# A change to a kernel

A Trainium2 kernel in Tile. Each change is traced through the code before it is run; then its result is given, and at the end why.

## The inputs

From the reference program:

~~~python
D_MODEL = 1024
BATCH = 1
SEQ = 2048
DEPTH = 1
N_MIXERS = 2
D_RNN = 1280
LRU_BLOCKS = 16
LRU_BLOCK_W = D_RNN // LRU_BLOCKS
CONV_W = 4
LRU_C = 8.0
N_HEADS = 16
N_KV_HEADS = 4
HEAD_DIM = 64
GROUP = N_HEADS // N_KV_HEADS
WINDOW = 128
ATT_BLOCK = WINDOW
Q_DIM = N_HEADS * HEAD_DIM
KV_DIM = N_KV_HEADS * HEAD_DIM
QKV_DIM = Q_DIM + 2 * KV_DIM
N_GROUPS = 4
EXPERTS_PER_GROUP = 8
N_EXPERTS = N_GROUPS * EXPERTS_PER_GROUP
TOP_K = 2
D_EXPERT = 512
MOE_BLOCK = 128
ALPHA = (2 * DEPTH) ** 0.25
BETA = (8 * DEPTH) ** -0.25
LN_EPS = 1e-5
N_REC_LAYERS = (DEPTH + N_MIXERS - 1) // N_MIXERS
N_ATT_LAYERS = DEPTH // N_MIXERS
kernel_name = 'hybrid_rglru_swa_sink_alibi_hmoe'
~~~

The reference program's inputs, by name, type and shape:

~~~text
x: float32 [1, 2048, 1024]
rec_w_in: float32 [1, 1024, 2560]
rec_conv_w: float32 [1, 4, 1280]
rec_conv_b: float32 [1, 1280]
rec_w_r: float32 [1, 16, 80, 80]
rec_b_r: float32 [1, 1280]
rec_w_i: float32 [1, 16, 80, 80]
rec_b_i: float32 [1, 1280]
rec_lambda: float32 [1, 1280]
rec_w_out: float32 [1, 1280, 1024]
att_w_qkv: float32 [0, 1024, 1536]
att_sinks: float32 [0, 16]
att_w_o: float32 [0, 1024, 1024]
moe_w_group: float32 [1, 1024, 4]
moe_b_group: float32 [1, 4]
moe_w_expert: float32 [1, 1024, 32]
moe_b_expert: float32 [1, 32]
moe_w1: float32 [1, 32, 1024, 512]
moe_w3: float32 [1, 32, 1024, 512]
moe_w2: float32 [1, 32, 512, 1024]
ln_g: float32 [1, 2, 1024]
ln_b: float32 [1, 2, 1024]
~~~

## The kernel

This version passes the check below. Parts that the changes do not touch are left out, as marked.

~~~python
from contextlib import ExitStack
import concourse.bass as bass
import concourse.tile as tile
from concourse import mybir
from concourse.masks import make_identity
F32 = mybir.dt.float32
F16 = mybir.dt.float16
I32 = mybir.dt.int32
U32 = mybir.dt.uint32
AF = mybir.ActivationFunctionType
OP = mybir.AluOpType
AX = mybir.AxisListType
PSUM = bass.MemoryType.PSUM
P = 128
S = 2048
D = 1024
KD = D // P
# ... lines 18 to 24 stand in the diff
WS = 64.0
C_LRU = 8.0
NE = 32
NG = 4
EG = 8
# ... lines 30 to 36 stand in the diff
STATIC = 2
CAPS = [176, 176, 224, 192, 184, 176, 168, 164, 160, 160, 156, 152, 152, 148, 148, 144, 140, 140, 136, 136,
        128, 128, 128, 126, 124, 120, 120, 120, 120, 116, 112, 112]
ORDER = [0, 1] + [r for i in range(15) for r in (2 + i, 17 + i)]
TAIL = [11, 14, 16, 18, 20, 21, 23, 24, 25, 27, 28, 29, 30, 31, 32, 33]
RING, RAWS = 10, 4
NOV = 64
PASSES = ((0, 0), (0, 1), (1, 0))
def sides(j):
    lo = (P * j) // BW * BW
    hi = -(-(P * (j + 1)) // BW) * BW
    out = []
    if lo < P * j:
        out.append((j - 1, lo - P * (j - 1), P))
    if hi > P * (j + 1):
        out.append((j + 1, 0, hi - P * (j + 1)))
    return out
NSIDE = [sum(b - a for _, a, b in sides(j)) for j in range(NT)]
WIDE = [j for j in range(NT) if 3 * NSIDE[j] > P]
# ... lines 56 to 58 left out
def dve(n):
    return 0.07 + n / 960
def act(n):
    return 0.05 + n / 1140
class K:
    pass
class Buf:
    def __init__(b, tag):
        b.tag, b.left, b.taken, b.free = tag, 0, False, 0.0
class Plan:
    LAT = {"PE": 0.25, "ACT": 0.2, "DVE": 0.2, "SP": 1.0, "POOL": 1.0, "-": 0.0}
    PRE = {"SP": 0.65, "POOL": 1.6}
# ... lines 71 to 75 left out
        s.slots, s.ops, s.last = slots, [], {}
    def op(s, eng, us, emit, after=(), behind=(), dma=0.0, uses=(), want=1e9, table=None, kind=None):
        o = Plan.Op()
        o.eng, o.us, o.emit, o.dma, o.want, o.table = eng, us, emit, dma, want, table
        o.after, o.behind, o.uses = list(after), list(behind), list(uses)
        if kind:
            if kind in s.last:
                o.behind.append(s.last[kind])
            s.last[kind] = o
        for b in o.uses:
            b.left += 1
        o.next, o.start, o.end, o.i = [], None, None, len(s.ops)
        for a in o.after + o.behind:
            a.next.append(o)
        s.ops.append(o)
        return o
    def ready(s, o, free):
# ... lines 93 to 97 left out
        for a in o.after:
            if a.end is None:
                return None
            t = max(t, a.end + (0.02 if a.eng == o.eng and not a.dma else s.LAT[a.eng]))
# ... lines 102 to 110 left out
    def run(s):
        for o in reversed(s.ops):
            for n in o.next:
                w = n.want - o.us
                if o in n.after:
                    w -= s.LAT[o.eng] + (o.dma + s.PRE[o.eng] if o.dma else 0.0)
                o.want = min(o.want, w)
        wait = {e: sorted((o for o in s.ops if o.eng == e), key=lambda o: (o.want, o.i)) for e in s.LAT}
        idle = dict.fromkeys(s.LAT, 0.0)
        free = {t: [0.0] * n for t, n in s.slots.items()}
        order, dma, table = [], 0.0, None
        while any(wait.values()):
            best = None
            for e in wait:
                top = None
                for o in wait[e][:80]:
                    if top and top[0] <= idle[e] and o.want > top[1]:
                        break
                    t = s.ready(o, free)
# ... lines 130 to 132 left out
                    if o.dma:
                        t = max(t, dma - s.AHEAD)
                    w = o.want
                    if o.table and not (table and table in o.table):
# ... lines 137 to 141 left out
            if not best:
                for e in wait:
                    cv = lambda o: o.emit.__qualname__.replace("<locals>.","")+o.eng+str(round(o.want)) + str([(n, c.cell_contents) for n, c in zip(o.emit.__code__.co_freevars, o.emit.__closure__ or ()) if isinstance(c.cell_contents, int)])
                    print("STUCK", e, [(cv(o), round(o.want), [(b.tag, [cv(x) for x in s.ops if x.uses.count(free[b.tag][0]) and x.start is None]) for b in o.uses if not b.taken and not isinstance(free[b.tag][0], float)], [cv(a) for a in o.after if a.end is None], [cv(a) for a in o.behind if a.start is None]) for o in wait[e][:6]])
# ... lines 146 to 148 left out
            if o.table and not (table and table in o.table):
                table = o.table[0]
                t += s.SWITCH
            o.end = idle[o.eng] = t + o.us
            if o.dma:
                dma = o.end = max(dma, o.end + s.PRE[o.eng]) + o.dma
# ... lines 155 to 163 left out
            order.append(o)
        for o in sorted(order, key=lambda o: (o.start, o.i)):
            o.emit()
def plan_setup(tc, io, k, cst):
# ... lines 168 to 170 left out
    k.identh = t([P, P], F16, "identh")
    k.iota32 = t([P, NE], F32, "iota32")
    k.dif = t([P, P], F32, "dif")
    k.before = t([P, P], F16, "before")
    k.earlier = t([NE, NE], F32, "earlier")
    k.ones = t([P, P], F16, "ones")
    k.rows = t([P, NTOK, 2, 4], I32, "rows")
    k.dest = t([P, NTOK, 2], I32, "dest")
    k.ex = t([P, NTOK, 2], F32, "ex")
    k.msum = t([P, NTOK + 1, NE], F16, "msum")
    empty = t([P, 32, 4], I32, "empty")
    k.wrt = t([P, KD, 40], F32, "wrt")
# ... lines 183 to 186 left out
    k.steps = t([P, NTOK], F32, "steps")
# ... lines 188 to 193 left out
    k.turnof = t([P, NE], F16, "turnof")
    k.vals = t([NE, 2], F16, "vals")
    k.R_ = t([NE, NE], F16, "R_")
    kinds = sorted({(w, n) for cap in CAPS for _, w, n in units(cap)})
    part = t([P, len(kinds), 3], F32, "part")
    k.part = {key: part[:, i, 0:2] for i, key in enumerate(kinds)}
    def pool():
# ... lines 201 to 206 left out
        iota(k.steps, [[P, NTOK]], 0, 0)
        for v, x in ((k.zero, 0.0), (k.ones, 1.0), (k.rows, 0), (k.msum[:, 0], 0.0), (empty, 0), (empty[:, :, 1], 2 * S)):
            nc.gpsimd.memset(v, x)
        for j in range(2):
            nc.gpsimd.iota(k.rows[:, :, j, 0], pattern=[[P, NTOK]], base=0, channel_multiplier=1)
            nc.gpsimd.iota(k.rows[:, :, j, 1], pattern=[[2 * P, NTOK]], base=j, channel_multiplier=2)
# ... lines 213 to 222 left out
    def vector():
        nc.vector.tensor_copy(k.identh, k.ident)
        nc.vector.tensor_scalar(k.before, k.dif, 0.0, None, op0=OP.is_gt)
        nc.vector.tensor_scalar(k.earlier, k.dif[:NE, :NE], 0.0, None, op0=OP.is_lt)
        for b, i in ((k.bonus_row, k.iota32[:NE]), (k.bonus_col, k.pcol[:NE])):
            nc.vector.tensor_scalar(b, i, -1.0, float(STATIC), op0=OP.mult, op1=OP.add)
            nc.vector.tensor_scalar(b, b, 0.0, 2.0 * S, op0=OP.max, op1=OP.mult)
        for i, (w, n) in enumerate(kinds):
            if n < w:
                pc, sl = k.part[w, n], part[:, i, 2:3]
                nc.vector.scalar_tensor_tensor(sl, pc[:, 0:1], float(-w), k.pcol, op0=OP.mult, op1=OP.add)
                nc.vector.tensor_scalar(sl, sl, float(n), 2.0 * S * P / w, op0=OP.is_ge, op1=OP.mult)
                nc.vector.tensor_add(pc[:, 1:2], pc[:, 1:2], sl)
    def tables():
        tv = k.table.rearrange("(p a b) w -> p a (b w)", p=P, b=32)
        nc.sync.dma_start(tv, empty.rearrange("p b w -> p (b w)")[:, None, :].to_broadcast([P, tv.shape[1], P]))
    def router():
        nc.sync.dma_start(k.wrt, io["w_rt"])
        row = io["b_rt"]
        nc.sync.dma_start(k.brt, bass.AP(tensor=row.tensor, offset=row.offset, ap=[[0, P], [1, 40]]))
    a = plan.op("POOL", 12.0, pool, want=0.0)
    b = plan.op("DVE", 4.0, vector, [a], want=100.0)
    k.tables = plan.op("SP", 0.5, tables, [a], dma=4.0, want=120.0)
    k.router = plan.op("SP", 1.0, router, dma=0.5, want=110.0)
    k.set_up = [a, b]
    k.cleared = []
    for i in range(16):
        def clear(i=i):
            n = 2 * S // 16
            nc.sync.dma_start(k.ybuf[i * n:(i + 1) * n].rearrange("(p r) (b c) -> p (r b) c", p=P, c=P),
                              k.zero[:, None, :].to_broadcast([P, n * D // P // P, P]))
        k.cleared.append(plan.op("SP", 0.5, clear, [a], dma=2.91, want=150.0 + 20.0 * i, kind="clear"))
EARLY = {"wgraw": 1, "xraw": 2, "xt": 12, "wraw": 2, "wsp": 3, "xr": 2, "xc": 4, "xs": 4, "ge": 3, "nb": 2, "tg": 4, "ta": 2,
         "th": 2}
LATE = {"y": 12, "xrow": 2, "rxT": 1, "route": 2}
PS1 = {"mm": 3, "ri": 2, "o": 2, "rt": 1}
class Recurrence:
    def __init__(s, tc, io, k, early, late, eps, lps):
        s.tc, s.nc, s.io, s.k, s.plan = tc, tc.nc, io, k, k.plan
        s.early, s.late, s.eps, s.lps = early, late, eps, lps
        s.early_ops, s.late_ops = [], []
        s.tiles = {}
    def e(s, shape, dtype, name, bufs=None):
# ... lines 266 to 271 stand in the diff
        return o
    def vectors(s):
        nc, e = s.nc, s.e
        vec = s.vec = e([P, NT, 8], F32, "vec")
        small = {n: e([P, NT], F32, n) for n in ("na", "ex", "den", "q", "q2", "ser", "rl", "sp", "ch", "nch")}
        na, ex, den, q, q2, ser, rl, sp, s.ch, s.nch = small.values()
        s.cw, s.bh = e([P, NT, 4], F32, "cw"), e([P, NT, 2], F32, "bh")
        s.tiny = e([P, 1], F32, "tiny")
        s.carry, s.hlast = e([P, NT, 3], F32, "carry"), e([P, NT], F32, "hlast")
        lam = vec[:, :, 7]
        def scaled():
            nc.vector.tensor_scalar(s.cw, vec[:, :, 0:4], 1.0 / WS, None, op0=OP.mult)
            nc.vector.tensor_scalar(s.bh, vec[:, :, 5:7], 0.5, None, op0=OP.mult)
            nc.vector.memset(s.carry, 0.0)
            nc.vector.memset(s.hlast, 0.0)
# ... lines 287 to 304 left out
        a = s.op("SP", 0.5, lambda: nc.sync.dma_start(vec, s.io["vec"]), dma=0.2)
        s.vec_ready = s.op("DVE", 0.5, scaled, [a])
        b = s.op("ACT", 0.4, exps, [a], table="e")
        s.decay_ready = s.op("DVE", 2.5, series, [b])
    def gate_weights(s):
        nc = s.nc
        wg = s.wg = s.e([P, 2, 2, NT, P], F16, "wg")
        wn = s.wn = s.e([P, 2, NT, P], F16, "wn")
        wnl = s.wnl = s.e([P, 2, len(WIDE), P], F16, "wnl")
        s.wg_ready = {}
        for u0 in range(0, NT, 2):
            sl = slice(u0, u0 + 2)
            for g, nm in ((0, "w_r"), (1, "w_i")):
                for side in (False, True):
                    raw, cell = Buf("wgraw"), {}
                    def load(cell=cell, nm=nm, sl=sl, side=side):
                        cell["raw"] = s.e([P, 2, P], F32, "wgraw")
                        nc.sync.dma_start(cell["raw"], s.io[nm + ("s" if side else "")][:, sl, :])
                    def hi(cell=cell, g=g, sl=sl, side=side):
                        nc.scalar.activation(wn[:, g, sl] if side else wg[:, g, 0, sl], cell["raw"], AF.Copy, scale=WS)
                    def lo(cell=cell, g=g, sl=sl, side=side, u0=u0):
# ... lines 326 to 330 left out
                        for i in range(2):
                            j, n = u0 + i, NSIDE[u0 + i]
                            if j in WIDE:
                                o, p = wnl[:, g, WIDE.index(j)], slice(0, P)
# ... lines 335 to 338 left out
                    a = s.op("SP", 0.5, load, dma=0.36, uses=[raw])
                    b = s.op("ACT", act(256), hi, [a], uses=[raw])
                    c = s.op("DVE", dve(256), lo, [b], uses=[raw])
                    for j in (u0, u0 + 1):
                        s.wg_ready.setdefault((j, g), []).extend([b, c])
    def out_weights(s):
        nc = s.nc
        wo = s.wo = s.l([P, 2, NT, D], F16, "wo")
        s.lng, s.lnb = s.l([P, D], F32, "lng"), s.l([P, D], F32, "lnb")
        s.epst = s.l([P, 1], F32, "epst")
        s.wo_ready = []
        for j in range(NT):
            raw, cell = Buf("xrow"), {}
            def load(cell=cell, j=j):
                cell["raw"] = s.l([P, D], F32, "xrow")
                nc.sync.dma_start(cell["raw"], s.io["w_out"][j * P:(j + 1) * P, :])
            def hi(cell=cell, j=j):
                nc.scalar.activation(wo[:, 0, j], cell["raw"], AF.Copy, scale=WS)
            def lo(cell=cell, j=j):
                nc.vector.scalar_tensor_tensor(wo[:, 1, j], cell["raw"], WS, wo[:, 0, j], op0=OP.mult, op1=OP.subtract)
            a = s.op("SP", 0.5, load, dma=1.46, uses=[raw], late=True, kind="xrow")
            b = s.op("ACT", act(D), hi, [a], uses=[raw], late=True)
            c = s.op("DVE", dve(D), lo, [b], uses=[raw], late=True)
            s.wo_ready += [b, c]
        def norms():
            for t, row in ((s.lng, s.io["ln_g"][0:1, :]), (s.lnb, s.io["ln_b"][0:1, :])):
                nc.sync.dma_start(t, bass.AP(tensor=row.tensor, offset=row.offset, ap=[[0, P], [1, D]]))
        def scaled():
            for t in (s.lng, s.lnb):
                nc.vector.tensor_scalar(t, t, ALPHA / 2, None, op0=OP.mult)
            nc.vector.memset(s.epst, EPS * WS * WS)
        a = s.op("SP", 1.0, norms, dma=2.9, late=True)
# ... lines 371 to 384 stand in the diff
                    nc.scalar.activation(t[:, 0], cell["raw"], AF.Copy)
# ... lines 386 to 397 stand in the diff
        def hi():
            t = s.tiles["w", c, j] = s.e([P, 2, KD, P], F16, "wsp")
            nc.scalar.activation(t[:, 0], cell["raw"], AF.Copy, scale=WS)
# ... lines 401 to 418 stand in the diff
                    for i, (a, b) in enumerate(PASSES):
# ... lines 420 to 471 stand in the diff
                    src = s.tiles["xs", c, i]
                    if part is None:
                        nc.sync.dma_start(t[r:r + b - a], src[a:b])
                    else:
                        nc.sync.dma_start(t[r:r + b - a, 0], src[a:b, part])
# ... lines 477 to 492 stand in the diff
                i = WIDE.index(j)
                seq += [(s.wn[:n, g, j], nbt[:n, 0]), (s.wn[:n, g, j], nbt[:n, 1]), (s.wnl[:n, g, i], nbt[:n, 0])]
            else:
                seq.append((s.wn[:3 * n, g, j], nbt[:3 * n, 0]))
# ... lines 497 to 522 stand in the diff
        def norm():
            nc.vector.scalar_tensor_tensor(t0(), t0(), 1.0, T.pop(("th", c, j)), op0=OP.add, op1=OP.mult)
        def root():
            nc.scalar.activation(t0(), t0(), AF.Sqrt, scale=0.25, bias=s.tiny)
        def gated():
# ... lines 528 to 553 stand in the diff
        def load():
            cell["z"] = s.l([P, D], F32, "xrow")
            nc.sync.dma_start(cell["z"], s.io["x"][r0:r0 + P, :])
# ... lines 557 to 563 stand in the diff
        def add(n):
            if n == 0:
                cell["st"] = s.l([P, 2, 6], F32, "st", 2)
            z = cell["z"][:, n * 512:(n + 1) * 512]
            nc.vector.scalar_tensor_tensor(z, z, ALPHA * WS, cell["o", n], op0=OP.mult, op1=OP.add)
            nc.vector.bn_stats(cell["st"][:, n], z)
            if n == 1:
                cell["mv"] = s.l([P, 2], F32, "mv", 2)
                nc.vector.bn_aggr(cell["mv"], cell["st"].rearrange("p a b -> p (a b)"))
        def root():
            cell["sd"] = s.l([P, 1], F32, "sd", 2)
            nc.scalar.activation(cell["sd"], cell["mv"][:, 1:2], AF.Sqrt, bias=s.epst)
        def norm():
            z = cell["z"]
            nc.vector.scalar_tensor_tensor(z, z, cell["mv"][:, 0:1], s.lng, op0=OP.subtract, op1=OP.mult)
            nc.vector.reciprocal(cell["sd"], cell["sd"])
        def shift(h):
            z = cell["z"][:, h * 512:(h + 1) * 512]
            nc.vector.scalar_tensor_tensor(z, z, cell["sd"], s.lnb[:, h * 512:(h + 1) * 512], op0=OP.mult, op1=OP.add)
        def store():
# ... lines 584 to 593 stand in the diff
        o = s.op("DVE", 1.3, norm, [last, o], uses=[st, row], late=True)
        hs = [s.op("DVE", 0.6, lambda h=h: shift(h), [o], uses=[st, row], late=True) for h in range(2)]
        k.x1_ready.append(s.op("SP", 0.5, store, hs, dma=1.46, uses=[row], want=at + 40.0, late=True))
        s.route(i, cell, hs, row, st, at)
    def route(s, t, cell, x_ops, row, st, at):
        nc, k, l = s.nc, s.k, s.l
        xT = Buf("rxT")
        def transposes(h):
            if h == 0:
                cell["xT"] = l([P, KD, P], F32, "rxT")
            pt = cell["pt"] = s.lps.tile([P, 4, P], F32, name="rt", bufs=PS1["rt"])
# ... lines 605 to 607 left out
        def copy(h):
            nc.scalar.activation(cell["xT"][:, 4 * h:4 * h + 4], cell["pt"], AF.Copy)
        def logits():
            pl = cell["pl"] = s.lps.tile([P, 4, P], F32, name="rt", bufs=PS1["rt"])
            for d in range(KD):
                nc.tensor.matmul(pl[:, 0, :40], cell["xT"][:, d], k.wrt[:, d], start=(d == 0), stop=(d == KD - 1))
        def choose():
# ... lines 615 to 633 left out
            A = cell["A"] = l([P, 2, NE], F16, "rA", 2)
            for j in range(2):
                nc.vector.tensor_scalar(A[:, j], k.iota32, ex[:, j:j + 1], None, op0=OP.is_equal)
            M = cell["M"] = l([P, NE], F16, "rM", 2)
# ... lines 638 to 652 left out
        def prefix():
            pp = cell["pp"] = s.lps.tile([P, 4, P], F32, name="rt", bufs=PS1["rt"])
# ... lines 655 to 662 left out
        def scatter(j):
            sc = nc.gpsimd.indirect_dma_start(
                out=k.table, out_offset=bass.IndirectOffsetOnAxis(ap=k.dest[:, t, j:j + 1], axis=0),
# ... lines 666 to 669 left out
        for h in range(2):
            p = Buf("rt")
            o = s.op("PE", 0.9, lambda h=h: transposes(h), [x_ops[h], *k.set_up], uses=[p, row, xT], want=at + 25.0,
                     kind="route", late=True)
            cs.append(s.op("ACT", 0.5, lambda h=h: copy(h), [o], uses=[p, xT], late=True, kind="rcopy"))
        p = Buf("rt")
        o = s.op("PE", 0.6, logits, cs + [k.router], uses=[p, xT], want=at + 28.0, kind="route", late=True)
        c = s.op("DVE", 2.0, choose, [o], uses=[p, st], late=True, kind="choose")
        k.chosen.append(c)
        e = s.op("ACT", 0.4, exps, [c], uses=[st], table="e", late=True)
        g = s.op("DVE", 0.4, gates, [e], uses=[st], late=True)
        p = Buf("rt")
        o = s.op("PE", 0.2, prefix, [c], uses=[p, st], want=at + 31.0, kind="route", late=True)
        d = s.op("DVE", 0.5, places, [o], uses=[p, st], late=True)
        for j in range(2):
# ... lines 685 to 711 stand in the diff
    nc = k.nc
    c = {}
    psum = lambda: s.lps.tile([P, 4, P], F32, name="rt", bufs=PS1["rt"])
    def count():
        tot = k.msum[:, NTOK]
        c["pc"] = psum()
        nc.tensor.matmul(c["pc"][:NE, 0, :NE], k.ones[:, :NE], tot, start=True, stop=True)
# ... lines 719 to 735 left out
    def experts():
# ... lines 737 to 739 left out
        c["tb"] = s.l([NE, P], F16, "tb")
# ... lines 741 to 746 left out
    a, b, d = Buf("rt"), Buf("rt"), Buf("rt")
    o = s.op("PE", 0.2, count, [k.chosen[-1]], uses=[a], kind="route", late=True)
    o = s.op("DVE", 0.9, rank, [o], uses=[a], late=True)
    o = s.op("PE", 0.2, order, [o], uses=[b], kind="route", late=True)
    k.ranked = s.op("DVE", 0.4, experts, [o], uses=[b], late=True)
    o = s.op("PE", 0.1, spread, [k.ranked], uses=[d], kind="route", late=True)
    k.turned = s.op("DVE", 0.1, turns, [o], uses=[d], late=True)
class Completion:
    def __init__(s, k):
        s.k = k
        s.steps = [("DVE", 0.3, s.both), ("PE", 0.2, s.counts), ("DVE", 2.5, s.blocks), ("DVE", 1.2, s.overflow),
                   ("SP", 0.5, s.put_list), ("DVE", 1.2, s.experts), ("DVE", 1.2, s.turns), ("DVE", 2.1, s.last), ("DVE", 1.8, s.before),
                   ("DVE", 1.8, s.before2), ("PE", 0.6, s.count), ("DVE", 1.0, s.base), ("DVE", 1.4, s.place),
                   ("DVE", 1.4, s.tile), ("DVE", 1.0, s.row), ("DVE", 2.3, s.row2), ("PE", 1.0, s.token),
                   ("DVE", 1.0, s.check)]
    def take(s, sc):
        half, f = sc.bitcast(F16), 0
# ... lines 764 to 768 left out
        s.A = part(2 * NTOK * NE, F16).rearrange("p (a e) -> p a e", e=NE)
        s.C = part(NTOK * NE, F16).rearrange("p (t e) -> p t e", e=NE)
        s.B = part((NTOK + 1) * NE, F16).rearrange("p (t e) -> p t e", e=NE)
        s.ct, s.c, s.run, s.vi, s.one = part(2 * NTOK), part(NTOK), part(NE), part(2), part(NE)
        s.a, s.q, s.w = part(NTOK), part(NTOK), part(NTOK)
        s.I = part(NTOK * NTOK, F16).rearrange("p (t a) -> p t a", a=NTOK)
        f = 1536
        s.two = part(NOV * 2, F16)[:NE].rearrange("p (i n) -> p i n", i=2)
        s.over, s.nb, s.upto, s.scr, s.oh, s.ovone = (part(NE)[:NOV] for _ in range(6))
        s.ovs, s.lst = part(4)[:NOV], part(2)[:NOV].bitcast(I32)
        s.cmp = half[:NOV, :NE * NTOK].rearrange("p (e b) -> p e b", b=NTOK)
        s.pos = sc[:, :NTOK * NE].rearrange("p (t e) -> p t e", e=NE)
        s.Q = half[:, :NTOK * P].rearrange("p (t b) -> p t b", b=P)
# ... lines 782 to 788 left out
    def blocks(s):
        v = s.k.nc.vector
        v.tensor_sub(s.over, s.pb[:, 1], s.k.caps)
        shape = [NOV, NE, NTOK]
        v.tensor_tensor(s.cmp, s.over[:, :, None].to_broadcast(shape), s.k.steps[:NOV, None, :].to_broadcast(shape),
                        op=OP.is_gt)
        v.tensor_reduce(s.nb, s.cmp, axis=AX.X, op=OP.add)
        v.memset(s.ovone, 1.0)
        v.tensor_tensor_scan(s.upto, s.ovone, s.nb, 0.0, op0=OP.mult, op1=OP.add)
# ... lines 798 to 800 left out
    def overflow(s):
        v = s.k.nc.vector
        v.tensor_sub(s.over, s.nb, s.upto)
        v.scalar_tensor_tensor(s.over, s.over, s.k.pcol[:NOV], s.ovone, op0=OP.add, op1=OP.mult)
        v.scalar_tensor_tensor(s.over, s.over, float(P), s.k.caps, op0=OP.mult, op1=OP.add)
# ... lines 806 to 812 left out
    def experts(s):
        ex = s.k.ex.rearrange("p t j -> p (t j)")
        shape = [P, 2 * NTOK, NE]
        s.k.nc.vector.tensor_tensor(s.A, ex[:, :, None].to_broadcast(shape), s.k.iota32[:, None, :].to_broadcast(shape),
                                    op=OP.is_equal)
    def turns(s):
        s.k.nc.vector.tensor_mul(s.A, s.A, s.k.turnof[:, None, :].to_broadcast([P, 2 * NTOK, NE]))
    def last(s):
# ... lines 821 to 824 left out
        shape = [P, NTOK, NE]
# ... lines 826 to 833 left out
    def before2(s):
        for t in range(8, NTOK):
            s.k.nc.vector.tensor_add(s.B[:, t + 1], s.B[:, t], s.C[:, t])
    def count(s):
        mm = s.k.nc.tensor.matmul
        s.pt, s.pp = s.k.psum(), s.k.psum()
        flat = lambda x: x.rearrange("p t e -> p (t e)")
        mm(s.pt[:, :NE], s.k.ones, s.B[:, NTOK], start=True, stop=True)
        mm(s.pp, s.k.before, flat(s.C), start=True, stop=False)
        mm(s.pp, s.k.ones, flat(s.B[:, :NTOK]), start=False, stop=True)
    def base(s):
# ... lines 845 to 847 left out
        v.tensor_tensor(s.pos, s.pp.rearrange("p (t e) -> p t e", e=NE),
                        s.run[:, None, :].to_broadcast([P, NTOK, NE]), op=OP.add)
# ... lines 850 to 852 left out
    def tile(s):
        v = s.k.nc.vector
        shape = [P, NTOK, NTOK]
        v.tensor_tensor(s.I, s.c[:, :, None].to_broadcast(shape), s.k.steps[:, None, :].to_broadcast(shape), op=OP.is_ge)
        v.tensor_reduce(s.a, s.I, axis=AX.X, op=OP.add)
        v.tensor_scalar(s.a, s.a, -1.0, None, op0=OP.add)
        v.tensor_tensor(s.I, s.a[:, :, None].to_broadcast(shape), s.k.iota32[:, None, :NTOK].to_broadcast(shape),
                        op=OP.is_equal)
# ... lines 861 to 885 left out
def moe(tc, io, k, base):
# ... lines 887 to 894 left out
        raw = k.wraw.tile([P, 2048], F32, name="raw")
# ... lines 896 to 935 left out
            b.pt = k.psy.tile([P, 2, 512], F16, name="tr", bufs=MOE["tr"]).rearrange("p a (c s) -> p (a c) s", s=P)[:, :2 * m]
# ... lines 937 to 981 left out
            pt = b.pt[a] = k.psy.tile([P, 2, 512], F16, name="tr", bufs=MOE["tr"]).rearrange("p a (i t) -> p (a i) t", t=P)
# ... lines 983 to 986 left out
                b.xT = tile_([P, 2, KD, NX], F16, "xT")
# ... lines 988 to 1023 left out
    class Tail:
# ... lines 1025 to 1040 left out
        def root(b):
            b.sd = tile_([P, 1], F32, "tsd")
            nc.scalar.activation(b.sd, b.mv[:, 1:2], AF.Sqrt, bias=k.eps2)
        def norm(b):
# ... lines 1045 to 1056 left out
    at, now = {}, base
# ... lines 1058 to 1099 left out
    def plan_fetch(t):
        b = B[t]
        xT = buf[b, "xT"] = Buf("xT")
        copies = buf[b, "copies"] = []
        for v in [b] + b.units:
            xg, xs = buf[v, "xg"], Buf("exs" if v is b else "sxs")
# ... lines 1106 to 1109 left out
            hi = add("x_hi", "ACT", act(n), v.x_hi, [f], uses=[xs, xg])
            lo = plan.op("DVE", dve(n), v.x_lo, [hi], uses=[xs, xg])
            for a in range(2 if v is b else 1):
                pt = Buf("tr")
                if v is b:
                    us, m, what, put = 0.45, 8 * b.n, lambda a=a: b.transpose(a), lambda a=a: b.put_xT(a)
                else:
                    us, m, what, put = 0.057 * v.c / 64, 2 * v.c, v.transpose, lambda v=v: v.put_xT(b.xT)
                p = add("x", "PE", us, what, [lo if v is not b or a else hi], uses=[xs, pt], want=at[b, "x"])
                copies.append(add("xT", "ACT", act(m), put, [p], uses=[pt, xT]))
    def plan_weight(t, n, h):
        raw, w = Buf("raw"), Buf("w")
        key = (t, n, h)
        def load():
            raws[key] = load_raw(n, h, rows[t])
        def hi():
            B[t].W[n, h] = split_hi(raws[key])
        def lo():
            split_lo(B[t].W[n, h], raws.pop(key))
        regs = [reg[t]] if reg[t] else []
        r = add("raw", "SP", 0.5, load, behind=[k.early_done] + [x.op for x in regs], dma=2.91, uses=[raw] + regs)
        a = add("w_hi", "ACT", 1.8, hi, [r], uses=[raw, w])
        weight[key] = (w, [a, plan.op("DVE", 2.2, lo, [a], uses=[raw, w])])
    def parts(t, n):
        return [weight[t, n, h][0] for h in range(2)], [o for h in range(2) for o in weight[t, n, h][1]]
    def plan_up(t):
        b = B[t]
        hT = buf[b, "hT"] = Buf("hT")
        hids, silus, us, m = [Buf("hid"), Buf("hid")], [], up_us(b), 2 * b.cap
        ready = buf[b, "h"] = []
        for n in ("w1", "w3"):
            ws, ops = parts(t, n)
            for h in range(2):
                ph, hid = Buf("h"), hids[h]
                o = add("up", "PE", us, lambda n=n, h=h: b.up(n, h), ops + buf[b, "copies"],
                        uses=ws + [buf[b, "xT"], ph], want=at[b, n, h])
                soon = at[b, n, h] + us + 1.0
                if n == "w1":
                    silus.append(add("silu", "ACT", act(m), lambda h=h: b.silu(h), [o], uses=[ph, hid], want=soon,
                                     table="s"))
                else:
                    x = plan.op("DVE", dve(m), lambda h=h: b.hidden(h), [o, silus[h]], uses=[ph, hid], want=soon)
                    x = add("h_hi", "ACT", act(m), lambda h=h: b.h_hi(h), [x, started], uses=[hid, hT])
                    ready += [x, plan.op("DVE", dve(m), lambda h=h: b.h_lo(h), [x], uses=[hid, hT])]
    def plan_down(t):
        b = B[t]
        ws, ops = parts(t, "w2")
        scatters[t], ys = [], []
        for h in range(2):
            py = Buf("yp")
            o = add("down", "PE", 2.6, lambda h=h: b.down(h), ops + buf[b, "h"], uses=ws + [buf[b, "hT"], py],
                    want=at[b, h])
            ys.append(plan.op("DVE", 0.65, lambda h=h: b.y(h), [o], uses=[py, buf[b, "xg"]], want=at[b, h] + 4.0))
        scatters[t].append(plan.op("POOL", 1.05, b.put_y, ys, dma=1.46 * b.n / P, want=at[b, 1] + 6.0,
                                   uses=[buf[b, "xg"], buf[b, "idx"]]))
        for u in b.units:
            py = Buf("yp")
            o = add("down", "PE", 2.0 if u.w == 32 else 2.8, lambda u=u: u.down(b), ops + buf[b, "h"],
                    uses=ws + [buf[b, "hT"], py], want=at[u])
            y = plan.op("DVE", dve(u.c), u.y, [o], uses=[py, buf[u, "xg"]], want=at[u] + 5.0)
            scatters[t].append(plan.op("POOL", 1.05, u.put_y, [y], dma=1.46 * u.w / P, want=at[u] + 7.0,
                                       uses=[buf[u, "xg"]]))
    def plan_completion():
        c = Completion(k)
        sc, py, pq = Buf("y01"), [Buf("yp"), Buf("yp")], [Buf("yp")]
        pb = [Buf("yp")]
        o = plan.op("DVE", 0.01, lambda: c.take(tile_([P, 2, D], F32, "y01").rearrange("p j c -> p (j c)")), [k.turned],
                    behind=[k.late_done], uses=[sc])
        for i, (e, us, f) in enumerate(c.steps):
            us_ = [sc] + (pb if f in (c.counts, c.blocks, c.overflow) else py if f in (c.count, c.base) else
                         pq if f in (c.token, c.check) else [])
            o = plan.op(e, us, f, [o], uses=us_, want=at["end", 5] + 8.0 * i)
        return o
    def plan_tail(i, complete):
        b, y, r = Tail(i), Buf("y01"), TAIL[i]
        end = at["end", min(r, NE)]
        o = add("tail", "POOL", 1.05, b.fetch, [complete] + [x for t in range(min(r - 1, NE)) for x in scatters[t]],
                dma=2.91, uses=[y], want=end)
        for e, us, f in (("DVE", 1.14, b.add), ("DVE", 1.35, b.stats), ("ACT", 0.2, b.root), ("DVE", 1.2, b.norm),
                         ("DVE", 1.3, b.shift)):
            o = plan.op(e, us, f, [o, norms], uses=[y], want=end + 15.0, table="q" if e == "ACT" else None)
        add("out", "POOL", 1.05, b.store, [o], uses=[y], dma=1.46, want=end + 25.0)
# ... lines 1192 to 1194 left out
    for r in range(NE + 1):
        ups = [(r, n, h) for n in ("w1", "w3") for h in range(2) if r < NE]
        downs = [(r - 1, "w2", h) for h in range(2) if r > 0]
        for key in downs + ups if r == STATIC else ups + downs:
            plan_weight(*key)
    def start():
        k.hT = [once([P, 2, KF, NX], F16, f"hT{i}") for i in range(MOE["hT"])]
        k.lng2, k.lnb2, k.eps2 = once([P, D], F32, "lng2"), once([P, D], F32, "lnb2"), once([P, 1], F32, "eps2")
        k.tok = once([P, NTOK], I32, "tok")
# ... lines 1204 to 1206 left out
    def load_norms():
        for t, row in ((k.lng2, io["ln_g"][1:2, :]), (k.lnb2, io["ln_b"][1:2, :])):
            nc.sync.dma_start(t, bass.AP(tensor=row.tensor, offset=row.offset, ap=[[0, P], [1, D]]))
    started = plan.op("DVE", 2.0, start, behind=[k.late_done], want=base)
    norms = plan.op("SP", 1.0, load_norms, behind=[started], dma=2.9, want=base + 100.0)
# ... lines 1212 to 1216 left out
    for i in range(NTOK):
# ... lines 1218 to 1221 left out
    again = nc.values_load(k.nover[:, 1:2], min_val=0, max_val=NTOK)
# ... lines 1223 to 1252 left out
    with tc.For_i(0, again, 1) as i:
        t = Tail(0)
        t.y = tile_([P, 2, D], F32, "y01")
        nc.sync.dma_start(t.y.rearrange("p j c -> p (j c)"),
                          k.ybuf.rearrange("(t j) c -> t (j c)", j=2)[bass.ds(i * P, P), :])
        for f in (t.add, t.stats, t.root, t.norm, t.shift):
            f()
        nc.sync.dma_start(k.out[bass.ds(i * P, P), :], t.y[:, 0])
def program(tc, io, out):
    k = K()
    k.out, k.nc = out, tc.nc
    plan = k.plan = Plan({**EARLY, **LATE, **PS1, **MOE})
    k.x1_ready, k.chosen, k.scattered = [], [], []
# ... lines 1266 to 1271 stand in the diff
        def pool(c, name, **kw):
            return c.enter_context(tc.tile_pool(name=name, bufs=1, reuse_waits="tile", **kw))
        keep = pool(cx, "keep")
        early, late = ExitStack(), ExitStack()
        rec = Recurrence(tc, io, k, pool(early, "early"), pool(late, "late", side="right"),
                         pool(early, "early_ps", space=PSUM), pool(late, "late_ps", side="right", space=PSUM))
        plan_setup(tc, io, k, keep)
        end = rec.add(8.0)
        plan_rank(rec, k)
        def weights_pools():
            early.close()
            k.wsp = cx.enter_context(tc.tile_pool(name="w", bufs=RING, reuse_waits="tile"))
            k.wraw = cx.enter_context(tc.tile_pool(name="raw", bufs=RAWS, reuse_waits="tile"))
# ... lines 1285 to 1291 left out
        moe(tc, io, k, end + 30.0)
def prepare(inp):
# ... lines 1294 to 1296 left out
    vec = np.stack([inp["rec_conv_w"][0][t] for t in range(4)]
                   + [inp["rec_conv_b"][0], inp["rec_b_r"][0], inp["rec_b_i"][0], inp["rec_lambda"][0]], axis=-1)
    w_in = inp["rec_w_in"][0].reshape(KD, P, 2 * NT, P).transpose(2, 1, 0, 3)
    def gate_tiles(w):
# ... lines 1301 to 1303 left out
        own = np.zeros((P, NT, P), w.dtype)
        side = np.zeros((P, NT, P), w.dtype)
        for j in range(NT):
# ... lines 1307 to 1309 left out
            if j not in WIDE:
# ... lines 1311 to 1315 left out
    w_rt = np.zeros((D, 40), x.dtype)
# ... lines 1317 to 1321 left out
    return {
        "x": f(x), "xT": f(x.T), "vec": f(vec.reshape(NT, P, 8).transpose(1, 0, 2)),
        "w_in": f(w_in), "w_r": f(w_r), "w_rs": f(w_rn), "w_i": f(w_i), "w_is": f(w_in_),
        "w_rt": f(w_rt.reshape(KD, P, 40).transpose(1, 0, 2)), "b_rt": b_rt,
        "w1": f(inp["moe_w1"][0].reshape(NE, KD, P, F).transpose(0, 2, 1, 3).reshape(NE * P, KD * F)),
        "w3": f(inp["moe_w3"][0].reshape(NE, KD, P, F).transpose(0, 2, 1, 3).reshape(NE * P, KD * F)),
        "w2": f(inp["moe_w2"][0].reshape(NE, KF, P, D).transpose(0, 2, 1, 3).reshape(NE * P, KF * D)),
        "w_out": f(inp["rec_w_out"][0]), "ln_g": f(inp["ln_g"][0]), "ln_b": f(inp["ln_b"][0]),
    }
def kernel(**inputs):
# ... lines 1332 to 1336 left out
    io = {n: nc.dram_tensor(n, a.shape, mybir.dt.from_np(a.dtype), kind="ExternalInput").ap()
          for n, a in arrays.items()}
    out = nc.dram_tensor("out", (S, D), F32, kind="ExternalOutput").ap()
    with tile.TileContext(nc) as tc:
        program(tc, io, out)
    r = run_bass_kernel_spmd(nc, [arrays], core_ids=[0])
    return np.asarray(r.results[0]["out"]).reshape(1, S, D)
~~~

## The check

Each version is built for the chip and then run in the instruction-level simulator with its race detector on. The run must end, and the outputs must be finite and agree with the reference within bounds. A version can fail by a data race, a semaphore race, a deadlock, NaN or inf, wrong values, a read of memory that it has not written, or a refusal by the build. The simulator fills memory that was never written with NaN and refuses most reads of bytes that still belong to an earlier tile. Tile gives a tile its slot at its first write; tiles of one tag take their slots in the order in which the code first writes them, while other ready work may be reordered; a deadlock over slots is found when the kernel is built.

## Change 1, to the kernel above

~~~diff
--- before.py
+++ after.py
@@ -18,7 +18,8 @@
 R = 1280
 NT = R // P
 TC = 512
-NCH = S // TC
+CH = [(0, 512), (512, 512), (1024, 512), (1536, 256), (1792, 256)]
+OUTS = [(), (1, 2, 3, 4), (1, 2, 3, 4), (1, 3, 5, 7), (4, )]
 BW = 80
 ALPHA = 2.0 ** 0.25
 EPS = 1e-5
@@ -30,7 +31,6 @@
 F = 512
 KF = F // P
 NTOK = S // P
-TPC = TC // P
 TE = S + P
 RX = 2.0 / ALPHA
 LOGIT_PAD = -1e30
@@ -266,6 +266,10 @@
         return s.early.tile(shape, dtype, name=name, bufs=bufs or EARLY.get(name, 1))
     def l(s, shape, dtype, name, bufs=None):
         return s.late.tile(shape, dtype, name=name, bufs=bufs or LATE.get(name, 1))
+    def f32(s, c, name):
+        return s.e([P, TC], F32, name)[:, :CH[c][1]]
+    def pair(s, c, name):
+        return s.e([P, 2, TC], F16, name)[:, :, :CH[c][1]]
     def op(s, eng, us, emit, *a, late=False, kind=None, **kw):
         o = s.plan.op(eng, us, emit, *a, kind=kind or (eng, emit.__qualname__), **kw)
         (s.late_ops if late else s.early_ops).append(o)
@@ -371,14 +375,15 @@
         s.norm_ready = s.op("DVE", 1.2, scaled, [a], late=True)
     def load_x(s, c):
         nc = s.nc
+        t0, n = CH[c]
         for d in range(KD):
             tag = "xraw" if c or d < 2 else "tg" if d < 6 else "ta"
             raw, xt, cell = Buf(tag), Buf("xt"), {}
             def load(cell=cell, d=d, tag=tag):
-                cell["raw"] = s.e([P, TC], F32, tag)
-                nc.sync.dma_start(cell["raw"], s.io["xT"][d * P:(d + 1) * P, c * TC:(c + 1) * TC])
+                cell["raw"] = s.f32(c, tag)
+                nc.sync.dma_start(cell["raw"], s.io["xT"][d * P:(d + 1) * P, t0:t0 + n])
             def hi(cell=cell, d=d):
-                t = s.tiles["xt", c, d] = s.e([P, 2, TC], F16, "xt")
+                t = s.tiles["xt", c, d] = s.pair(c, "xt")
                 if c:
                     nc.vector.tensor_copy(t[:, 0], cell["raw"])
                 else:
@@ -386,12 +391,12 @@
             def lo(cell=cell, d=d):
                 t = s.tiles["xt", c, d]
                 nc.vector.tensor_sub(t[:, 1], cell["raw"], t[:, 0])
-            a = s.op("SP", 0.5, load, dma=0.73, uses=[raw], kind="xraw")
-            b = s.op("DVE" if c else "ACT", 0.34 if c else act(TC), hi, [a], uses=[raw, xt], kind="xhi")
-            s.xt[c, d] = xt, [b, s.op("DVE", dve(TC), lo, [b], uses=[raw, xt])]
+            a = s.op("SP", 0.5, load, dma=0.73 * n / TC, uses=[raw], kind="xraw")
+            b = s.op("DVE" if c else "ACT", 0.34 * n / TC if c else act(n), hi, [a], uses=[raw, xt], kind="xhi")
+            s.xt[c, d] = xt, [b, s.op("DVE", dve(n), lo, [b], uses=[raw, xt])]
     def load_w(s, c, j):
         nc = s.nc
-        raw, w, cell = Buf("wraw"), Buf("wsp"), {}
+        w, cell = Buf("wsp"), {}
         def load():
             cell["raw"] = s.e([P, KD, P], F32, "wraw")
             nc.sync.dma_start(cell["raw"], s.io["w_in"][j])
@@ -401,18 +406,29 @@
         def lo():
             t = s.tiles["w", c, j]
             nc.vector.scalar_tensor_tensor(t[:, 1], cell["raw"], WS, t[:, 0], op0=OP.mult, op1=OP.subtract)
+        def keep():
+            nc.sync.dma_start(s.k.wpre[j], s.tiles["w", c, j].rearrange("p a d m -> p (a d m)"))
+        def again():
+            t = s.tiles["w", c, j] = s.e([P, 2, KD, P], F16, "wsp")
+            nc.sync.dma_start(t.rearrange("p a d m -> p (a d m)"), s.k.wpre[j])
+        if c:
+            return w, [s.op("SP", 0.5, again, [s.kept[j]], dma=1.46, uses=[w], kind="whi")]
+        raw = Buf("wraw")
         a = s.op("SP", 0.5, load, dma=1.46, uses=[raw], kind="wraw")
         b = s.op("ACT", act(D), hi, [a], uses=[raw, w], kind="whi")
-        return w, [b, s.op("DVE", dve(D), lo, [b], uses=[raw, w])]
+        d = s.op("DVE", dve(D), lo, [b], uses=[raw, w])
+        s.kept[j] = s.op("SP", 0.5, keep, [b, d], dma=1.46, uses=[w], kind="keep", want=s.at + 30.0)
+        return w, [b, d]
     def project(s, c, j, at):
         nc = s.nc
+        s.at = at
         w, ws = s.load_w(c, j)
-        p = Buf("mm")
+        p, us = Buf("mm"), 0.65 * CH[c][1] / TC
         n = 1 if j in (NT, NT - 1) else KD
         for d0 in range(0, KD, n):
             def mm(d0=d0):
                 if d0 == 0:
-                    s.tiles["mm", c, j] = s.eps.tile([P, TC], F32, name="mm", bufs=PS1["mm"])
+                    s.tiles["mm", c, j] = s.eps.tile([P, TC], F32, name="mm", bufs=PS1["mm"])[:, :CH[c][1]]
                 o, wt = s.tiles["mm", c, j], s.tiles["w", c, j]
                 for d in range(d0, d0 + n):
                     x = s.tiles["xt", c, d]
@@ -420,52 +436,52 @@
                         nc.tensor.matmul(o, wt[:, a, d], x[:, b], start=(d == 0 and i == 0),
                                          stop=(d == KD - 1 and i == 2))
             xs = [s.xt[c, d] for d in range(d0, d0 + n)]
-            o = s.op("PE", 0.65 * n, mm, ws + [y for x in xs for y in x[1]], uses=[w, p] + [x[0] for x in xs],
-                     want=at + 0.65 * d0, kind="proj")
+            o = s.op("PE", us * n, mm, ws + [y for x in xs for y in x[1]], uses=[w, p] + [x[0] for x in xs],
+                     want=at + us * d0, kind="proj")
         return p, o
     def branch(s, c, j, at):
-        nc = s.nc
+        nc, N = s.nc, CH[c][1]
         p, o = s.project(c, NT + j, at)
         xr, xc, xs = Buf("xr"), Buf("xc"), Buf("xs")
         key = (c, j)
         def copy():
-            s.tiles["xr", c, j] = s.e([P, TC + 3], F32, "xr")
+            s.tiles["xr", c, j] = s.e([P, TC + 3], F32, "xr")[:, :N + 3]
             nc.scalar.activation(s.tiles["xr", c, j][:, 3:], s.tiles.pop(("mm", c, NT + j)), AF.Copy)
         def conv(ts):
             xr = s.tiles["xr", c, j]
             if ts[0] == 0:
                 nc.vector.tensor_copy(xr[:, 0:3], s.carry[:, j])
-                nc.vector.tensor_copy(s.carry[:, j], xr[:, TC:TC + 3])
-                s.tiles["xc", c, j] = s.e([P, TC], F32, "xc")
+                nc.vector.tensor_copy(s.carry[:, j], xr[:, N:N + 3])
+                s.tiles["xc", c, j] = s.f32(c, "xc")
             xc = s.tiles["xc", c, j]
             for t in ts:
                 if t == 0:
-                    nc.vector.tensor_scalar(xc, xr[:, 0:TC], s.cw[:, j, 0:1], s.vec[:, j, 4:5], op0=OP.mult, op1=OP.add)
+                    nc.vector.tensor_scalar(xc, xr[:, 0:N], s.cw[:, j, 0:1], s.vec[:, j, 4:5], op0=OP.mult, op1=OP.add)
                 else:
-                    nc.vector.scalar_tensor_tensor(xc, xr[:, t:t + TC], s.cw[:, j, t:t + 1], xc,
+                    nc.vector.scalar_tensor_tensor(xc, xr[:, t:t + N], s.cw[:, j, t:t + 1], xc,
                                                    op0=OP.mult, op1=OP.add)
         def split():
-            xs, xc = s.e([P, 2, TC], F16, "xs"), s.tiles["xc", c, j]
+            xs, xc = s.pair(c, "xs"), s.tiles["xc", c, j]
             s.tiles["xs", c, j] = xs
             nc.vector.tensor_copy(xs[:, 0], xc)
             nc.vector.tensor_sub(xs[:, 1], xc, xs[:, 0])
-        o = s.op("ACT", act(TC), copy, [o], uses=[p, xr])
-        o = s.op("DVE", 1.25, lambda: conv((0, 1)), [o, s.vec_ready], uses=[xr, xc])
-        o = s.op("DVE", 1.25, lambda: conv((2, 3)), [o], uses=[xr, xc])
-        s.xcs[key] = xc, xs, s.op("DVE", 0.95, split, [o], uses=[xc, xs])
+        o = s.op("ACT", act(N), copy, [o], uses=[p, xr])
+        o = s.op("DVE", 0.14 + 2 * dve(N), lambda: conv((0, 1)), [o, s.vec_ready], uses=[xr, xc])
+        o = s.op("DVE", 2 * dve(N), lambda: conv((2, 3)), [o], uses=[xr, xc])
+        s.xcs[key] = xc, xs, s.op("DVE", 1.5 * dve(N), split, [o], uses=[xc, xs])
     def other(s, c, j, at):
         nc = s.nc
         p, o = s.project(c, j, at)
         ge = Buf("ge")
         def gelu():
-            s.tiles["ge", c, j] = s.e([P, TC], F32, "ge")
+            s.tiles["ge", c, j] = s.f32(c, "ge")
             nc.scalar.activation(s.tiles["ge", c, j], s.tiles.pop(("mm", c, j)), AF.Gelu_apprx_tanh, scale=1.0 / WS)
-        s.ges[c, j] = ge, s.op("ACT", 0.6, gelu, [o], uses=[p, ge], table="g", want=at + 8.0)
+        s.ges[c, j] = ge, s.op("ACT", 0.1 + act(CH[c][1]), gelu, [o], uses=[p, ge], table="g", want=at + 8.0)
     def neighbours(s, c, j):
         nc = s.nc
         nb = Buf("nb")
         def copies():
-            t = s.tiles["nb", c, j] = s.e([P, 2, TC], F16, "nb")
+            t = s.tiles["nb", c, j] = s.pair(c, "nb")
             r = 0
             for part in (None,) if j in WIDE else (0, 1, 0):
                 for i, a, b in sides(j):
@@ -477,16 +493,16 @@
                     r += b - a
         n = len(sides(j)) * (1 if j in WIDE else 3)
         xs = [s.xcs[c, i] for i, _, _ in sides(j)]
-        o = s.op("SP", 0.5 * n, copies, [x[2] for x in xs], dma=NSIDE[j] * 0.0087, uses=[nb] + [x[1] for x in xs])
+        o = s.op("SP", 0.5 * n, copies, [x[2] for x in xs], dma=NSIDE[j] * 0.0087 * CH[c][1] / TC, uses=[nb] + [x[1] for x in xs])
         return nb, o
     def gate(s, c, j, g, nb, nb_op, at):
-        nc = s.nc
+        nc, N = s.nc, CH[c][1]
         p, t = Buf("ri"), Buf("tg")
         xc, xs, xs_op = s.xcs[c, j]
         n = NSIDE[j]
         wide = j in WIDE
         def mm():
-            o = s.tiles["ri", c, j, g] = s.eps.tile([P, TC], F32, name="ri", bufs=PS1["ri"])
+            o = s.tiles["ri", c, j, g] = s.eps.tile([P, TC], F32, name="ri", bufs=PS1["ri"])[:, :N]
             x, nbt = s.tiles["xs", c, j], s.tiles["nb", c, j]
             seq = [(s.wg[:, g, a, j], x[:, b]) for a, b in PASSES]
             if wide:
@@ -497,26 +513,31 @@
             for i, (a, b) in enumerate(seq):
                 nc.tensor.matmul(o, a, b, start=(i == 0), stop=(i == len(seq) - 1))
         def tanh():
-            t = s.tiles["t", c, j, g] = s.e([P, TC], F32, "tg")
+            t = s.tiles["t", c, j, g] = s.f32(c, "tg")
             nc.scalar.activation(t, s.tiles.pop(("ri", c, j, g)), AF.Tanh, scale=0.5 / WS, bias=s.bh[:, j, g:g + 1])
-        o = s.op("PE", 1.3 if wide else 0.87, mm, [xs_op, nb_op] + s.wg_ready[j, g], uses=[p, xs, nb], want=at,
+        o = s.op("PE", (1.3 if wide else 0.87) * N / TC, mm, [xs_op, nb_op] + s.wg_ready[j, g], uses=[p, xs, nb], want=at,
                  kind="gate")
-        return t, s.op("ACT", act(TC), tanh, [o, s.vec_ready], uses=[p, t], table="egs")
+        return t, s.op("ACT", act(N), tanh, [o, s.vec_ready], uses=[p, t], table="egs")
     def recur(s, c, j, at):
         nc, T = s.nc, s.tiles
+        t0_, N = CH[c]
         nb, nb_op = s.neighbours(c, j)
+        first = t0_ % TC == 0
         tr, r_op = s.gate(c, j, 0, nb, nb_op, at)
         ti, i_op = s.gate(c, j, 1, nb, nb_op, at + 1.0)
-        a, th, h, y = Buf("ta"), Buf("th"), Buf("th"), Buf("y")
+        a, th, h = Buf("ta"), Buf("th"), Buf("th")
+        if first:
+            s.ys[t0_ // TC, j] = Buf("y"), []
+        y, ready = s.ys[t0_ // TC, j]
         xc, _, xc_op = s.xcs[c, j]
         ge, ge_op = s.ges[c, j]
         t0 = lambda: T["t", c, j, 0]
         t1 = lambda: T["t", c, j, 1]
         def decay():
-            T["a", c, j] = s.e([P, TC], F32, "ta")
+            T["a", c, j] = s.f32(c, "ta")
             nc.scalar.activation(T["a", c, j], t0(), AF.Exp, scale=s.nch[:, j:j + 1], bias=s.nch[:, j:j + 1])
         def tanh():
-            T["th", c, j] = s.e([P, TC], F32, "th")
+            T["th", c, j] = s.f32(c, "th")
             nc.scalar.activation(T["th", c, j], t0(), AF.Tanh, scale=s.ch[:, j:j + 1], bias=s.ch[:, j:j + 1])
         def square():
             nc.scalar.activation(t0(), T["a", c, j], AF.Square)
@@ -528,26 +549,28 @@
             nc.vector.scalar_tensor_tensor(t1(), t1(), 1.0, T.pop(("xc", c, j)), op0=OP.add, op1=OP.mult)
         def scan():
             nc.vector.tensor_mul(t1(), t1(), t0())
-            h = T["h", c, j] = s.e([P, TC], F32, "th")
+            h = T["h", c, j] = s.f32(c, "th")
             nc.vector.tensor_tensor_scan(h, T.pop(("a", c, j)), t1(), s.hlast[:, j:j + 1], op0=OP.mult, op1=OP.add)
-            nc.vector.tensor_copy(s.hlast[:, j:j + 1], h[:, TC - 1:TC])
+            nc.vector.tensor_copy(s.hlast[:, j:j + 1], h[:, N - 1:N])
         def out():
             h = T.pop(("h", c, j))
             nc.vector.tensor_mul(h, h, T.pop(("ge", c, j)))
-            y = T["y", c, j] = s.l([P, 2, TC], F16, "y")
+            if first:
+                T["y", j, t0_ // TC] = s.l([P, 2, TC], F16, "y")
+            y = T["y", j, t0_ // TC][:, :, t0_ % TC:t0_ % TC + N]
             nc.vector.tensor_copy(y[:, 0], h)
             nc.vector.tensor_sub(y[:, 1], h, y[:, 0])
-        o1 = s.op("ACT", act(TC), decay, [r_op, s.decay_ready], uses=[tr, a], table="e")
-        o2 = s.op("ACT", act(TC), tanh, [r_op, s.decay_ready], uses=[tr, th], table="egs")
-        o3 = s.op("ACT", act(TC), square, [o1, o2], uses=[tr, a])
-        o4 = s.op("DVE", dve(TC), norm, [o3, o2], uses=[tr, th])
-        o5 = s.op("ACT", 0.7, root, [o4], uses=[tr], table="q")
-        o6 = s.op("DVE", dve(TC), gated, [i_op, xc_op], uses=[ti, xc])
-        o7 = s.op("DVE", 1.9, scan, [o5, o6, o1], uses=[tr, ti, a, h], kind=f"scan{j}")
-        s.ys[c, j] = y, s.op("DVE", 1.6, out, [o7, ge_op], uses=[h, ge, y], want=at + 14.0)
-    def out_tile(s, c, t, at):
+        o1 = s.op("ACT", act(N), decay, [r_op, s.decay_ready], uses=[tr, a], table="e")
+        o2 = s.op("ACT", act(N), tanh, [r_op, s.decay_ready], uses=[tr, th], table="egs")
+        o3 = s.op("ACT", act(N), square, [o1, o2], uses=[tr, a])
+        o4 = s.op("DVE", dve(N), norm, [o3, o2], uses=[tr, th])
+        o5 = s.op("ACT", 0.2 + act(N), root, [o4], uses=[tr], table="q")
+        o6 = s.op("DVE", dve(N), gated, [i_op, xc_op], uses=[ti, xc])
+        o7 = s.op("DVE", 0.2 + 3 * dve(N), scan, [o5, o6, o1], uses=[tr, ti, a, h], kind=f"scan{j}")
+        ready.append((t0_, s.op("DVE", 2.6 * dve(N), out, [o7, ge_op], uses=[h, ge, y], want=at + 14.0)))
+    def out_tile(s, i, at):
         nc, T, k = s.nc, s.tiles, s.k
-        i = c * TPC + t
+        c, t = divmod(i, TC // P)
         r0 = i * P
         row, st = Buf("xrow"), Buf("route")
         cell = {}
@@ -557,7 +580,7 @@
         def mm(n):
             o = cell["o", n] = s.lps.tile([P, 512], F32, name="o", bufs=PS1["o"])
             for j in range(NT):
-                y = T["y", c, j]
+                y = T["y", j, c]
                 for m, (a, b) in enumerate(PASSES):
                     nc.tensor.matmul(o, y[:, b, t * P:(t + 1) * P], s.wo[:, a, j, n * 512:(n + 1) * 512],
                                      start=(j == 0 and m == 0), stop=(j == NT - 1 and m == 2))
@@ -584,10 +607,11 @@
             nc.sync.dma_start(k.x1h[r0:r0 + P, :], cell["z"])
         ld = s.op("SP", 0.5, load, dma=1.46, uses=[row], late=True, kind="xrow")
         ys = [s.ys[c, j] for j in range(NT)]
+        done = [o for y in ys for t0, o in y[1] if t0 <= r0]
         last = ld
         for n in range(2):
             p = Buf("o")
-            o = s.op("PE", 6.5, lambda n=n: mm(n), [y[1] for y in ys] + s.wo_ready, uses=[p] + [y[0] for y in ys],
+            o = s.op("PE", 6.5, lambda n=n: mm(n), done + s.wo_ready, uses=[p] + [y[0] for y in ys],
                      want=at + 6.5 * n, kind="out", late=True)
             last = s.op("DVE", 1.35, lambda n=n: add(n), [o, last], uses=[p, row, st], late=True)
         o = s.op("ACT", 0.2, root, [last, s.norm_ready], uses=[st], table="q", late=True)
@@ -685,27 +709,29 @@
             k.scattered.append(s.op("POOL", 1.05, lambda j=j: scatter(j), [d, g, k.tables], uses=[st], dma=0.1,
                                     want=at + 36.0, late=True, kind="scatter"))
     def add(s, at):
-        s.xt, s.xcs, s.ges, s.ys = {}, {}, {}, {}
+        s.xt, s.xcs, s.ges, s.ys, s.kept = {}, {}, {}, {}, {}
         s.vectors()
         s.gate_weights()
         s.out_weights()
-        for c in range(NCH):
+        tiles = list(range(NTOK))
+        for c, (t0, n) in enumerate(CH):
+            f = n / TC
             s.load_x(c)
             for j in range(NT):
                 s.branch(c, j, at)
-                at += 5.2
+                at += 5.2 * f
                 s.other(c, j, at)
-                at += 5.2
+                at += 5.2 * f
                 if j:
                     s.recur(c, j - 1, at)
-                    at += 2.6 if j - 1 in WIDE else 1.75
-                if c and j in (1, 2, 3, 4):
-                    s.out_tile(c - 1, j - 1, at)
+                    at += (2.6 if j - 1 in WIDE else 1.75) * f
+                if j in OUTS[c]:
+                    s.out_tile(tiles.pop(0), at)
                     at += 13.0
             s.recur(c, NT - 1, at)
-            at += 1.75
-        for t in range(TPC):
-            s.out_tile(NCH - 1, t, at)
+            at += 1.75 * f
+        for t in tiles:
+            s.out_tile(t, at)
             at += 13.0
         return at
 def plan_rank(s, k):
@@ -1266,6 +1292,7 @@
     with ExitStack() as cx:
         dr = cx.enter_context(tc.tile_pool(name="dram", bufs=1, space=bass.MemoryType.DRAM))
         k.x1h = dr.tile([S, D], F32, name="x1h")
+        k.wpre = dr.tile([2 * NT, P, 2 * D], F16, name="wpre")
         k.table = dr.tile([NE * TE, 4], I32, name="table")
         k.olist = dr.tile([NOV, 2], I32, name="olist")
         k.ybuf = dr.tile([2 * S, D], F32, name="ybuf")
~~~

### Trace

1. Hunks in order.
 - Constants: `NCH` becomes `CH` (three chunks of 512, two of 256) plus `OUTS`; `TPC` goes.
 - New `f32`/`pair`: full-size tiles, sliced to the chunk width.
 - `load_x`: columns `t0:t0+n`, tags xraw/tg/ta/xt.
 - `load_w`: new DMAs `keep` (wsp to `wpre`) and `again` (`wpre` to wsp); wraw only for c=0.
 - `project`, `branch`, `other`, `neighbours`, `gate`: width N on mm, xr, xc, xs, ge, nb, ri, tg.
 - `recur`: y tile shared by two chunks; `s.ys` now holds a Buf and a list.
 - `out_tile`: global index i, filtered `done`.
 - `add`: new loops. `program`: DRAM tile `wpre`.

2. Chunk cover. 512+512+512+256+256 = 2048, with starts 0, 512, 1024, 1536, 1792. Output tiles: `OUTS` gives 0+4+4+4+1 = 13 pops, and `for t in tiles` does the last three, 13 to 15. That is 16 = NTOK, in ascending order, so `k.chosen[-1]` is still tile 15.

3. Do sliced tiles read anything unwritten? `f32` allocates [P, 512] and returns `[:, :N]`. For c=3, N=256: `xr` is `[:, :259]`; `copy` writes 3..258 and `conv((0, 1))` writes 0..2. The reads `xr[:, t:t+N]` for t=0..3 end at 258, and the carry read `xr[:, N:N+3]` is 256..258, all written. The PSUM views mm and ri are 256 fp32 columns of one bank; the matmul's moving operand `x[:, b]` is also 256 wide and `start` is on the first matmul. `nb` copies `src[a:b]` at equal widths. No stale columns are touched.

4. State across chunks. `scan` starts from `s.hlast` and stores `h[:, N - 1:N]`: at c=3 that is column 255, time 1791, and c=4 starts at 1792. `kind=f"scan{j}"` chains the scans. The conv lambdas share one default kind, so carry for c=4 is read after c=3 stored it. Tile's access tracking turns that emission order into waits. The recurrence is the same one, cut at another place.

5. y tile, c=0: `first` is 0 % 512 == 0, true; `s.ys[0, j]` and `T["y", j, 0]` are made. Middle, c=2: group 1024//512 = 2. Second to last, c=3: group 3, first; slice 0:256. Last, c=4: 1792 % 512 = 256, not first; `s.ys[3, j]` is reused and `out` writes `[:, :, 256:512]`. Could c=4's `out` be emitted before c=3's made the tile? Both carry the default kind (DVE, qualname of `out`), so each is behind the previous one; c=3's comes first. In `recur` the Buf `y` is the outer name, while `out` assigns its own local `y`, so no clash arises.

6. Which columns does each output tile read? Tile 12 is created at c=4, j=4: `divmod(12, 4)` = (3, 0), columns 0:128. `done` takes entries with t0 <= 1536, so only c=3's, all ten of which exist. Tile 13 has r0=1664 and columns 128:256: still only c=3. Tile 14, r0=1792, columns 256:384, takes both. Tile 15 likewise. Tiles 0 to 11 belong to groups finished one chunk earlier. Each matmul is thus planned after its writers, and Tile orders the actual reads behind those writes.

7. y slots: 12 for 10 tiles per group. At c=3, the third y of group 3 needs a group 2 tile released; tiles 8 to 11 release them and depend on c=2 only. Group 3's Bufs are held through tile 15, but c=4 takes no new y. Buf counts are complete before `plan.run` because all operations are created first. No cycle here.

8. `wpre`. Shape [20, 128, 2048] F16; j runs 0..19, matching `io["w_in"][j]`. The rearranged wsp tile is 2·8·128 = 2048 per partition, so both sides agree in shape and dtype, and no DMA cast is asked of the SP queue (the Trainium skill reserves casts for GpSimd). `t.rearrange` merges contiguous dims.

9. Is the DRAM round trip ordered? The skill's DMA page says two DMAs on one queue are not ordered, so a read after write needs the first's completion semaphore. `again` lists `[s.kept[j]]` in `after`, so it is emitted later; `wpre` is a tile from `dr`, and Tile tracks its write and read and adds that wait. `keep` itself follows `[b, d]`, so both hi and lo halves are written before it reads. For c=1..4 each `again` finds `wpre[j]`, kept once at c=0.

10. wsp ring, 3 slots. Could first writes come out of order, or `keep` deadlock it? At c=0 the first writer is ACT `hi`, afterwards SP `again`; both share `kind="whi"`, one chain. `keep` has `uses=[w]`, so the slot stays taken until it has been scheduled, and it waits only for hi and lo of its own tile. The planner scans `wait[e][:80]` sorted by want; `keep` is wanted at `s.at + 30.0`, or sooner through its `again`, and predecessors' wants are pulled below their successors', so no crowd of blocked SP operations appears to hide it. The lines that take and free Bufs are left out, so this rests on the visible counts. `s.at` is set in `project` before `load_w` is called.

11. Remaining names: `raw` in `load_w` is defined after the early return and used only for c=0; the closures use `cell`. `s.kept` is initialised in `add` before use. `s.k.wpre` is made before emission runs. No printed line still uses `NCH` or `TPC`; left-out lines cannot be checked. SBUF and PSUM tags keep their shapes, so on-chip space does not grow.

12. Low-level legality: `keep` and `again` are plain SP copies of 128 partitions, 4 KiB rows, far below the descriptor limit. ACT and DVE operands keep their dtypes; F16 slices at column 256 are aligned. fp16 hi and lo pass through DRAM bit for bit, so later chunks use the same weights.

13. Weighing. No step found a certain fault. The riskiest new access is `again` reading `wpre[j]`, closed by `[s.kept[j]]` together with the DRAM tile's tracking; next is the shared y tile, closed by `first` and `if t0 <= r0`. The remaining doubt is slot planning in lines not printed. The forecast is that the version will pass.

Verdict before the run: it passes the check (chance of passing: 83 in 100).

### Result

The version passed the check.

## Why change 1 passed

A near version deadlocked:

~~~text
DeadlockException: Deadlock detected!
Tile y_2373 (needed by I-2374, InstTensorCopy from kernel.py::561) is waiting for a slot of tag 'y' (without tag= or offset=, a tile's tag is its name) of pool 'late' (bufs=12); all of that tag's slots are held by y_1106, y_1185, y_1376, y_1441, y_1630, y_1699, y_1887, y_1935, y_1994, y_2177, y_804, y_873.
Tile rt_2476 (needed by I-2477, InstMatmult from kernel.py::637) is waiting for a slot of tag 'rt' (without tag= or offset=, a tile's tag is its name) of pool 'late_ps' (bufs=1); all of that tag's slots are held by rt_2422.
If the tiles on a line above must be live at the same time, raise bufs= for their tag or give some of them another tag.
[cut]
~~~

From that version to this one:

~~~diff
--- before.py
+++ after.py
@@ -528,6 +528,6 @@
         a, th, h = Buf("ta"), Buf("th"), Buf("th")
         if first:
-            s.ys[j] = Buf("y"), []
-        y, ready = s.ys[j]
+            s.ys[t0_ // TC, j] = Buf("y"), []
+        y, ready = s.ys[t0_ // TC, j]
         xc, _, xc_op = s.xcs[c, j]
         ge, ge_op = s.ges[c, j]
@@ -607,5 +607,5 @@
             nc.sync.dma_start(k.x1h[r0:r0 + P, :], cell["z"])
         ld = s.op("SP", 0.5, load, dma=1.46, uses=[row], late=True, kind="xrow")
-        ys = [s.ys[j] for j in range(NT)]
+        ys = [s.ys[c, j] for j in range(NT)]
         done = [o for y in ys for t0, o in y[1] if t0 <= r0]
         last = ld
~~~

The easiest thing to break was the planner's count of `y` slots. `LATE` gives 12 and a group holds ten, so the third `y` of the next group needs a slot whose last reader is already planned. In `add`, `s.recur(c, j - 1, at)` runs before `s.out_tile(tiles.pop(0), at)`. When tile 0 is created at c=1, j=1, group 1's entry for block 0 therefore already exists.

This version keeps both under `s.ys[t0_ // TC, j]`, and `out_tile` takes `s.ys[c, j]`, the same group as the data it reads, `T["y", j, c]`. `uses` then holds the right Bufs, and `done` gets the right writers. Chunk 4 rejoins group 3 because 1792 // 512 = 3.

The near version's `s.ys[j]` was overwritten first. Tile 0 then held group 1's Buf for block 0. `t0 <= r0` (512 <= 0) dropped that writer, and group 0's was never listed. No output tile held group 0's block 0 Buf, so the plan could count its slot free while its readers were still to be emitted. The message fits: `y_2373` waits with all twelve `y` slots held. Which readers the holders awaited is likely, not printed. The rule comes from code and message: a slot frees only after the tile's real readers.

On a chip. No chip run of this version is shown, and a pass in the simulator leaves that open.

The trace in hindsight. The forecast was right. Steps 5 to 7 decided it: `s.ys[3, j]` is shared by both short chunks, and tiles 8 to 11 free group 2's slots. They never asked what the group key prevents, namely `recur` replacing an entry before `out_tile` reads it, and step 13 ranked `again` above the y tile.

Step 10 is false where `keep` "waits only for hi and lo of its own tile": `kind="keep"` also puts it behind the previous `keep`. That step's ring verdict also rested on left-out planner lines. The pass settles the doubt about the wsp ring, the `wpre` round trip and slot planning in the build and simulator.

To carry over. When a change lets several chunks share a buffer and regroups the bookkeeping that plans its slots, check that the bookkeeping key separates every group still alive, in the order in which the plan is built, and matches the key of the data read.
